# A change to a kernel

A Trainium2 kernel in Tile for eight cores. Each change is traced through the code before it is run; then its result is given, and at the end why.

## The inputs

From the reference program:

~~~python
D_MODEL = 1024
BATCH = 1
SEQ = 512
DEPTH = 1
CHUNK = 64
D_MIX = D_MODEL
D_LRU = D_MIX // 2
D_SGU = D_MIX - D_LRU
LRU_HEADS = 8
LRU_HEAD_DIM = D_LRU // LRU_HEADS
CONV_WIDTH = 4
LRU_C = 8.0
SGU_HEADS = 8
SGU_HEAD_DIM = D_SGU // SGU_HEADS
SGU_BLOCK = 128
N_GROUPS = 4
EXPERTS_PER_GROUP = 8
N_EXPERTS = N_GROUPS * EXPERTS_PER_GROUP
TOP_K = 2
D_EXPERT = D_MODEL // 2
MOE_BLOCK = 512
EPS = 1e-6
kernel_name = "hybrid_rglru_gmlp_hmoe_block"
_drawn_inputs = setup_float32
def setup_float32(seed: int = 0) -> dict:
    key = jax.random.key(0)
    ks = jax.random.split(key, 32)
    f32 = jnp.float32
    L = DEPTH
    nrm = lambda k, shape, scale: jax.random.normal(k, shape, f32) * scale
    gain = lambda k, shape: 1.0 + 0.01 * jax.random.normal(k, shape, f32)
    base = jax.random.uniform(ks[10], (L, D_LRU), f32, 0.9, 0.999) ** (1.0 / LRU_C)
    lru_lambda = jnp.log(base) - jnp.log1p(-base)
    return {
        "x": nrm(ks[0], (BATCH, SEQ, D_MODEL), 1.0),
        "c": nrm(ks[1], (BATCH, D_MODEL), 1.0),
        "ada_w": nrm(ks[2], (L, D_MODEL, 6 * D_MODEL), D_MODEL ** -0.5),
        "ada_b": nrm(ks[3], (L, 6 * D_MODEL), 0.01),
        "norm1_g": gain(ks[4], (L, D_MODEL)),
        "w_in": nrm(ks[5], (L, D_MODEL, 2 * D_MIX), D_MODEL ** -0.5),
        "conv_w": nrm(ks[6], (L, CONV_WIDTH, D_LRU), CONV_WIDTH ** -0.5),
        "conv_b": nrm(ks[7], (L, D_LRU), 0.01),
        "gate_a_w": nrm(ks[8], (L, LRU_HEADS, LRU_HEAD_DIM, LRU_HEAD_DIM), LRU_HEAD_DIM ** -0.5),
        "gate_a_b": nrm(ks[9], (L, D_LRU), 0.01),
        "gate_i_w": nrm(ks[11], (L, LRU_HEADS, LRU_HEAD_DIM, LRU_HEAD_DIM), LRU_HEAD_DIM ** -0.5),
        "gate_i_b": nrm(ks[12], (L, D_LRU), 0.01),
        "lru_lambda": lru_lambda,
        "sgu_ln_g": gain(ks[13], (L, D_SGU)),
        "sgu_ln_b": nrm(ks[14], (L, D_SGU), 0.01),
        "sgu_w": nrm(ks[15], (L, SGU_HEADS, SGU_BLOCK, SGU_BLOCK), SGU_BLOCK ** -0.5),
        "sgu_b": gain(ks[16], (L, SGU_HEADS, SGU_BLOCK)),
        "w_out": nrm(ks[17], (L, D_MIX, D_MODEL), D_MIX ** -0.5),
        "norm2_g": gain(ks[18], (L, D_MODEL)),
        "router_group_w": nrm(ks[19], (L, D_MODEL, N_GROUPS), D_MODEL ** -0.5),
        "router_group_b": nrm(ks[20], (L, N_GROUPS), 0.01),
        "router_expert_w": nrm(ks[21], (L, D_MODEL, N_EXPERTS), D_MODEL ** -0.5),
        "router_expert_b": nrm(ks[22], (L, N_EXPERTS), 0.01),
        "expert_w1": nrm(ks[23], (L, N_EXPERTS, D_MODEL, D_EXPERT), D_MODEL ** -0.5),
        "expert_w3": nrm(ks[24], (L, N_EXPERTS, D_MODEL, D_EXPERT), D_MODEL ** -0.5),
        "expert_w2": nrm(ks[25], (L, N_EXPERTS, D_EXPERT, D_MODEL), D_EXPERT ** -0.5),
        "final_g": gain(ks[26], (D_MODEL,)),
    }
def setup_float32(seed=0):
    import zlib
    import numpy as np
    out = dict(_drawn_inputs(seed))
    spreads = {}
    factors = {'norm1_g': 12.86,
     'conv_b': 28.624,
     'gate_a_b': 64.0,
     'gate_i_b': 195.792,
     'sgu_ln_g': 200.0,
     'sgu_ln_b': 200.0,
     'sgu_b': 64.0,
     'norm2_g': 35.219,
     'router_group_b': 29.417,
     'router_expert_b': 118.173,
     'final_g': 164.374}
    for name, (base, spread) in spreads.items():
        noise = np.random.default_rng([zlib.crc32(name.encode()), seed]).standard_normal(out[name].shape)
        drawn = base * np.exp(spread * noise) if base else spread * noise
        out[name] = __import__('jax').numpy.asarray(drawn.astype(out[name].dtype))
    for name, factor in factors.items():
        out[name] = (out[name] * factor).astype(out[name].dtype)
    return out
def setup_inputs():
    return {k: jnp.asarray(v).astype(jnp.bfloat16) for k, v in setup_float32(0).items()}
~~~

## The kernel

This version passes the check below. Parts that the changes do not touch are left out, as marked.

~~~python
import math
import concourse.bass as bass
from concourse import mybir
BF = mybir.dt.bfloat16
F32 = mybir.dt.float32
ACT = mybir.ActivationFunctionType
OP = mybir.AluOpType
AX = mybir.AxisListType
ENG = mybir.EngineType
EPS = 1e-6
CAP = 72
OFF = 128 - CAP
OV = 2 * CAP - 128
LIM = CAP
YG = 29
HG = 39
def input_shard_spec():
    ax = ("core_a", "core_b", "hbm")
    return {
        "expert_w1": (None, ax, None, None),
        "expert_w3": (None, ax, None, None),
        "expert_w2": (None, ax, None, None),
# ... lines 23 to 26 left out
        "sgu_w": (None, ax, None, None),
        "sgu_b": (None, ax, None),
        "conv_w": (None, None, ax),
        "conv_b": (None, ax),
# ... lines 31 to 36 left out
def kernel(tc, ins, outs):
    nc = tc.nc
    ins = {k: v[tuple(slice(None) for _ in v.shape)] for k, v in ins.items()}
    V, S, G, T = nc.vector, nc.scalar, nc.gpsimd, nc.tensor
    with tc.sbuf_pool(name="sb", bufs=1) as pool, tc.psum_pool(name="ps", bufs=8) as pp:
        def sb(name, shape, dt=F32, tag=None):
            return pool.tile(shape, dt, name=name, tag=tag or name)
        def bank(name, dt=F32):
            return pp.tile([128, 512 if dt == F32 else 1024], dt, name=name, tag="bank")
        loads = []
        g2d = nc.dram_tensor("g2d", [3072], F32)
        g2d = g2d[:]
        def after(i, j):
            tc.add_manual_dep(i.ins, j.ins.name, mybir.DependencyInfo(mybir.DependencyClass.Sync, mybir.DependencyReason.DATA))
        def ld(out, in_, depth=None, eng=None):
            i = (eng or nc.sync).dma_start(out=out, in_=in_)
            if depth:
                if len(loads) >= depth:
                    after(i, loads[-depth])
                loads.append(i)
            return i
# ... lines 58 to 66 left out
        with tc.collective(replica_groups=[list(range(8))],
                           shared_outs=[modA[:], modB[:], statA[:], Yall[:], h2a[0][:], h2a[1][:], Wd[:],
                                        Yr[0][:], Yr[1][:], outA_[:]],
                           sems=13) as cc, \
                tc.manual_schedule(engines={ENG.SP, ENG.PE, ENG.Activation, ENG.DVE, ENG.Pool}):
            def send(i, dst, src, rep=None, rea=None, sizes=None):
                kw = dict(repeat=rep) if rep else dict(rearrange=rea)
                if sizes:
                    kw["sizes"] = sizes
                return cc.remote_dma_broadcast_einops(dst, src, remote_sem=cc.sems[i], **kw)
            def got(i, inc, dst):
                cc.wait_inc(cc.sems[i], inc, acquire=[dst])
            ccol = sb("ccol", [128, 1], BF)
            ld(ccol[:], ins["c"].rearrange("a p -> p a"))
            ada = sb("ada", [128, 6144], BF)
            ld(ada[:, 0:2048], ins["ada_w"][0][:, 0:2048])
            pidS = nc.sync.partition_id()
            xt = sb("xt", [128, 4, 1024], BF)
            xv = ins["x"][0].rearrange("(n p) d -> p n d", p=128)
            ld(xt[:, 0:2], xv[:, 0:2])
            vecs = sb("vecs", [65, 128], BF)
            chv = sb("chv", [8, 64], BF)
            gw = sb("gw", [64, 2, 64], BF)
            sguw = sb("sguw", [128, 128], BF)
            lngb = sb("lngb", [128, 2, 64], BF)
            wr = sb("wr", [128, 8, 36], BF)
            rb = sb("rb", [64, 36], BF)
            def small():
                def l(out, in_):
                    ld(out, in_, eng=nc.gpsimd)
                l(vecs[0:48], ins["ada_b"][0].rearrange("(m p) -> m p", p=128))
                l(vecs[48:56], ins["norm1_g"][0].rearrange("(m p) -> m p", p=128))
                l(vecs[56:64], ins["norm2_g"][0].rearrange("(m p) -> m p", p=128))
            def l_sgub():
                ld(vecs[64:65], ins["sgu_b"][0], eng=nc.gpsimd)
            def small2():
                def l(out, in_):
                    ld(out, in_, eng=nc.gpsimd)
                l(chv[0:4], ins["conv_w"][0])
                for i, n in enumerate(("conv_b", "gate_a_b", "gate_i_b", "lru_lambda")):
                    l(chv[4 + i:5 + i], ins[n])
                l(gw[:, 0], ins["gate_a_w"][0, 0])
                l(gw[:, 1], ins["gate_i_w"][0, 0])
                l(sguw[:], ins["sgu_w"][0, 0])
                l(lngb[:, 0], ins["sgu_ln_g"].broadcast_to([128, 64]))
                l(lngb[:, 1], ins["sgu_ln_b"].broadcast_to([128, 64]))
                l(wr[:, :, 0:4], ins["router_group_w"][0].rearrange("(k p) g -> p k g", p=128))
                l(wr[:, :, 4:36], ins["router_expert_w"][0].rearrange("(k p) g -> p k g", p=128))
                l(rb[:, 0:4], ins["router_group_b"].broadcast_to([64, 4]))
                l(rb[:, 4:36], ins["router_expert_b"].broadcast_to([64, 32]))
            win = sb("win", [128, 8, 4, 64], BF)
            wv = ins["w_in"][0].rearrange("(k p) (q c) -> p k q c", p=128, q=4)
            def winld(k, e, p):
                ld(win[:, k], wv[:, k, :, bass.ds(p * 64, 64)], eng=e)
            for k in (0, 1, 3, 5, 7):
                winld(k, nc.sync, pidS)
            ld(xt[:, 2:4], xv[:, 2:4])
            D = 4
            for i in range(4):
                ld(ada[:, 2048 + 1024 * i:3072 + 1024 * i], ins["ada_w"][0][:, 2048 + 1024 * i:3072 + 1024 * i], D)
            wout = sb("wout", [128, 8, 1024], BF)
            for rr in range(4):
                for h in range(2):
                    wo = ins["w_out"][0, 512 * h:512 * h + 512].rearrange("(r c) d -> c r d", c=64)
                    ld(wout[64 * h:64 * h + 64, 2 * rr:2 * rr + 2], wo[:, 2 * rr:2 * rr + 2], D)
            w1, w3, w2 = {}, {}, {}
            def loadw(e, tag1, tag3, gate=None):
                for dst, name, tag in ((w1, "w1", tag1), (w3, "w3", tag3)):
                    t = sb("%s_%d" % (name, e), [128, 8, 512], BF, tag=tag)
                    src = ins["expert_" + name][0, e].rearrange("(k p) f -> p k f", p=128)
                    for i in range(4):
                        ld(t[:, 2 * i:2 * i + 2], src[:, 2 * i:2 * i + 2], D)
                    dst[e] = t
            for e in range(3):
                loadw(e, "w1_%d" % e, "w3_%d" % e)
            wz = sb("wz", [128, 512], BF)
            V.memset(wz[:], 0.0)
            pw = bank("warm")
            def warm(n):
                for i in range(n):
                    T.matmul(pw[:], wz[:, 0:128], wz[:], start=True, stop=True)
            warm(8)
            S.preload_act_table_set("natural_log_exp_and_others")
            th = sb("th", [128, 1])
            S.activation(th[:], ccol[:], ACT.Exp, scale=-1.0)
            pidA = nc.scalar.partition_id()
            for k in (2, 4, 6):
# ... lines 154 to 174 left out
            V.memset(one8[:], 1.0)
            idb = sb("idb", [128, 128], BF)
            V.tensor_copy(idb[:], idf[:])
            sel16 = sb("sel16", [128, 16])
            V.tensor_reduce(out=sel16[:], in_=idf[:].rearrange("p (a b) -> p b a", b=16), axis=AX.X, op=OP.add)
            V.tensor_copy(selw[:, 48:64], sel16[:])
            V.tensor_scalar(th[:], th[:], 1.0, None, OP.add)
            V.reciprocal(th[:], th[:])
            cond2 = sb("cond2", [128, 2], BF)
# ... lines 184 to 188 left out
            partA = sb("partA", [128, 16])
            V.tensor_reduce(out=partA[:], in_=psmA[:, 0:32].rearrange("p (m t) -> p m t", t=2), axis=AX.X, op=OP.add)
            incA = send(0, modA[:], partA[:], rep="R p f -> S p R f")
            l_sgub()
# ... lines 193 to 196 left out
            for e in range(2):
                G.iota(iof[:, e::2], pattern=[[0, 2], [1 - 2 * e, CAP]], base=-256 + e * (CAP - 1), channel_multiplier=0, allow_small_or_imprecise_dtypes=True)
                G.iota(iov[:, e::2], pattern=[[0, 2], [1 - 2 * e, OV]], base=CAP - 1 if e else OFF, channel_multiplier=0, allow_small_or_imprecise_dtypes=True)
            G.tensor_copy(iot[:], iof[:])
            io8 = sb("io8", [1, 8])
            G.iota(io8[:], pattern=[[64, 8]], base=0, channel_multiplier=0, allow_small_or_imprecise_dtypes=True)
            warm(3)
            xT = sb("xT", [128, 8, 512], BF)
            ssq = sb("ssq", [128, 4])
            rstd = sb("rstd", [128, 4])
            junk = sb("junk", [128, 1024], BF)
            wp2 = sb("wp2", [128, 1024], BF, tag="hs")
            def turnx(nn, k, eng):
                pst = bank("pst", BF)
                for kk in range(2):
                    for n in range(2):
                        T.transpose(pst[:, 256 * kk + 128 * n:256 * kk + 128 * n + 128],
                                    xt[:, 2 * nn + n, 128 * (k + kk):128 * (k + kk) + 128], idb[:])
                eng(xT[:, k:k + 2, 256 * nn:256 * nn + 256], pst[:, 0:512].rearrange("p (a b) -> p a b", a=2))
            def ssqx(nn, n, eng):
                a = ssq[:, 2 * nn + n:2 * nn + n + 1]
                if eng is V:
                    V.scalar_tensor_tensor(wp2[:], xt[:, 2 * nn + n], 1.0, xt[:, 2 * nn + n], OP.mult, OP.mult, accum_out=a)
                else:
                    S.activation(junk[:], xt[:, 2 * nn + n], ACT.Square, accum_out=a)
            def rstdx(nn):
                r = rstd[:, 2 * nn:2 * nn + 2]
                S.activation(r, ssq[:, 2 * nn:2 * nn + 2], ACT.Ln, scale=1.0 / 1024, bias=cst[:, 0:1])
                S.activation(r, r, ACT.Exp, scale=-0.5)
            for k in range(0, 8, 2):
                turnx(0, k, V.tensor_copy if k != 2 else S.copy)
            ssqx(0, 0, S)
            ssqx(0, 1, S)
            psv = bank("psv", BF)
            T.transpose(psv[:, 0:65], vecs[:], idb[0:65, 0:65])
            cv = sb("cv", [128, 65])
            V.tensor_copy(cv[:], psv[:, 0:65])
            warm(4)
            psv2 = bank("psv2", BF)
            ch = sb("ch", [64, 8])
            winf = win[:].rearrange("p k q c -> p k (q c)")
            wp = sb("wp", [128, 2, 8, 256], BF)
            mA = sb("mA", [128, 16])
            sg1 = sb("sg1", [128, 8])
            sh1 = sb("sh1", [128, 8, 2], BF)
            got(0, incA, modA[:])
            V.tensor_reduce(out=mA[:], in_=modA[:].rearrange("p r f -> p f r"), axis=AX.X, op=OP.add)
            V.tensor_add(mA[:], mA[:], cv[:, 0:16])
            V.scalar_tensor_tensor(sg1[:], mA[:, 8:16], 1.0, cv[:, 48:56], OP.add, OP.mult)
            def hi(k):
                if k < 3:
                    V.tensor_scalar(wp[:, 0, k], winf[:, k], sg1[:, k:k + 1], None, OP.mult)
                else:
                    S.activation(wp[:, 0, k], winf[:, k], ACT.Copy, scale=sg1[:, k:k + 1])
            def lo(k):
                V.scalar_tensor_tensor(wp[:, 1, k], winf[:, k], sg1[:, k:k + 1], wp[:, 0, k], OP.mult, OP.subtract)
            def uvmm(k, ns):
                for n in ns:
                    for hl in range(2):
                        T.matmul(psuv[:, 128 * n:128 * n + 128], xT[:, k, 128 * n:128 * n + 128], wp[:, hl, k, 128:256],
                                 start=False, stop=(k == 7 and hl == 1), skip_group_check=True)
            psz = [bank("psz%d" % hf) for hf in range(2)]
            def zmm(k, hf):
                for hl in range(2):
                    T.matmul(psz[hf][:, 0:256], wp[:, hl, k, 0:128], xT[:, k, 256 * hf:256 * hf + 256],
                             start=(k == 0 and hl == 0), stop=(k == 7 and hl == 1))
            psR = bank("psR")
            Rb = sb("Rb", [128, 512])
            def rmm(hf):
                for n in (2 * hf, 2 * hf + 1):
                    T.matmul(psR[:, 128 * n:128 * n + 128], rstd[:, n:n + 1].broadcast_to([128, 128]), idf[:], start=True, stop=True)
            hi(0)
            hi(1)
            lo(0)
            hi(2)
            lo(1)
            lo(2)
            rstdx(0)
            V.tensor_copy(sh1[:, :, 0], mA[:, 0:8])
            V.tensor_sub(sh1[:, :, 1], mA[:, 0:8], sh1[:, :, 0])
            for k in range(8):
                if k >= 3:
                    hi(k)
                    lo(k)
                uvmm(k, (0, 1))
                zmm(k, 0)
                if k == 2:
                    rmm(0)
                if k == 5:
                    T.transpose(psv2[0:64, 0:8], chv[:], idb[0:8, 0:8])
            S.copy(Rb[:, 0:256], psR[:, 0:256])
            V.tensor_copy(ch[:], psv2[0:64, 0:8])
            nsp = sb("nsp", [64, 1])
            ab = sb("ab", [64, 1])
            S.activation(ab[:], ch[:, 7:8], ACT.Abs)
            S.activation(ab[:], ab[:], ACT.Exp, scale=-1.0)
            S.activation(ab[:], ab[:], ACT.Ln, bias=1.0)
            ssqx(1, 0, S)
            ssqx(1, 1, V)
            psb2 = bank("psb2")
            for o in (0, 2):
                for k in range(8):
                    T.matmul(psb2[:, 128 + o:130 + o], winf[:, k, 64 * o:64 * o + 128], sh1[:, k], start=(k == 0), stop=(k == 7))
            rstdx(1)
            bch = sb("bch", [128, 4])
            V.tensor_reduce(out=bch[:, 0:2], in_=psb2[:, 128:132].rearrange("p (a b) -> p a b", a=2), axis=AX.X, op=OP.add)
            swk = sb("swk", [64, 1])
            V.tensor_reduce(out=swk[:], in_=ch[:, 0:4], axis=AX.X, op=OP.add)
            V.tensor_scalar(bch[:, 2:3], bch[:, 0:1], -1.0, None, OP.mult)
            cbias = sb("cbias", [64, 1])
            V.scalar_tensor_tensor(cbias[:], swk[:], bch[0:64, 0:1], ch[:, 4:5], OP.mult, OP.add)
            q = sb("q", [128, 515])
            V.tensor_scalar(q[0:64, 0:3], onesb[0:64, 0:3], bch[0:64, 2:3], None, OP.mult)
# ... lines 310 to 323 left out
            Y = sb("Y", [128, 8, 128], BF)
            Yv = Y[:].rearrange("p s (h t) -> p s h t", h=2)
            H = [slice(0, 256), slice(256, 512)]
            def conv(hf):
                c, o = H[hf], 256 * hf
                V.tensor_mul(q[:, 3 + o:259 + o], psz[hf][:, 0:256], Rb[:, c])
                if hf == 0:
                    turnx(1, 0, S.copy)
                    turnx(1, 2, S.copy)
                S.activation(xc[:, c], q[0:64, 3 + o:259 + o], ACT.Identity, scale=ch[:, 3:4], bias=cbias[:])
                for k in range(3):
                    V.scalar_tensor_tensor(xc[:, c], q[0:64, o + k:o + k + 256], ch[:, k:k + 1], xc[:, c], OP.mult, OP.add)
            def geluz(hf):
                c, o = H[hf], 256 * hf
                S.activation(gg[:, c], q[64:128, 3 + o:259 + o], ACT.Gelu_apprx_tanh, bias=bch[64:128, 0:1])
            psgt = [None, None]
            def gatemm(hf):
                c = H[hf]
                psgt[hf] = bank("psgate")
                T.matmul(psgt[hf][0:64, 0:256], gw[:, 0], xcb[:, c], start=True, stop=True)
                T.matmul(psgt[hf][0:64, 256:512], gw[:, 1], xcb[:, c], start=True, stop=True)
            def gatetanh(hf):
                c = H[hf]
                S.activation(tr[:, c], psgt[hf][0:64, 0:256], ACT.Tanh, scale=0.5, bias=hb[:, 0:1])
                S.activation(ti[:, c], psgt[hf][0:64, 256:512], ACT.Tanh, scale=0.5, bias=hb[:, 1:2])
            ys = sb("ys", [128, 2, 4, 128], BF)
            G.memset(ys[:, :, :, 0:64], 0.0)
# ... lines 351 to 369 left out
            U, W = slice(0, 64), slice(64, 128)
# ... lines 371 to 422 left out
            partB = sb("partB", [128, 32])
            V.tensor_reduce(out=partB[:], in_=psmB[:, 0:64].rearrange("p (m t) -> p m t", t=2), axis=AX.X, op=OP.add)
            incB = send(2, modB[:], partB[:], rep="R p f -> S p R f")
            S.preload_act_table_set("sqrt_and_others")
# ... lines 427 to 429 left out
            V.tensor_scalar(mul[:, H[0]], mul[:, H[0]], 1.0, None, OP.min)
            S.activation(mul[:, H[0]], mul[:, H[0]], ACT.Sqrt, scale=-0.25, bias=cst[0:64, 1:2])
            V.scalar_tensor_tensor(ti[:, H[1]], ti[:, H[1]], 1.0, xc[:, H[1]], OP.add, OP.mult)
            for n in range(4):
                if n == 2:
                    V.tensor_scalar(mul[:, H[1]], mul[:, H[1]], 1.0, None, OP.min)
                    S.activation(mul[:, H[1]], mul[:, H[1]], ACT.Sqrt, scale=-0.25, bias=cst[0:64, 1:2])
                V.tensor_scalar(vh[:, n], uv[:, n, W], mom[:, 0, n:n + 1], var[:, n:n + 1], OP.subtract, OP.mult)
            vhl = sb("vhl", [128, 2, 256], BF)
# ... lines 439 to 445 left out
            V.tensor_mul(mul[:, H[1]], mul[:, H[1]], ti[:, H[1]])
            V.tensor_tensor_scan(hs[:, H[0]], av[:, H[0]], mul[:, H[0]], 0.0, OP.mult, OP.add)
            G.tensor_mul(gg[:, H[0]], hs[:, H[0]], gg[:, H[0]])
            V.tensor_mul(ug[:], ug[:], pss[:, 0:256].rearrange("p (a b) -> p a b", a=4))
# ... lines 450 to 453 left out
            for hl in range(2):
                for n in range(4):
                    T.transpose(psy[hl][:, 128 * n:128 * n + 128], ys[:, hl, n], idb[:])
            V.tensor_tensor_scan(hs[:, H[1]], av[:, H[1]], mul[:, H[1]], hs[:, 255:256], OP.mult, OP.add)
            gv = [gg[:, H[hf]].rearrange("p (s t) -> p s t", s=4) for hf in range(2)]
            S.copy(Yv[0:64, 0:4, 0], gv[0])
            G.tensor_sub(Yv[0:64, 0:4, 1], gv[0], Yv[0:64, 0:4, 0])
            S.copy(Yv[64:128, :, 0], psy[0][64:128, 0:512].rearrange("p (s t) -> p s t", s=8))
            V.tensor_mul(gg[:, H[1]], hs[:, H[1]], gg[:, H[1]])
            S.copy(Yv[64:128, :, 1], psy[1][64:128, 0:512].rearrange("p (s t) -> p s t", s=8))
            V.tensor_copy(Yv[0:64, 4:8, 0], gv[1])
            iY = V.tensor_sub(Yv[0:64, 4:8, 1], gv[1], Yv[0:64, 4:8, 0])
            incY = send(3, Yall[:], Y[:], rea="R p S f -> S p R f")
            S.preload_act_table_set("natural_log_exp_and_others")
            got(2, incB, modB[:])
            mB = sb("mB", [128, 32])
            V.tensor_reduce(out=mB[:], in_=modB[:].rearrange("p r f -> p f r"), axis=AX.X, op=OP.add)
            after(loads[YG], V.tensor_add(mB[:], mB[:], cv[:, 16:48]))
            sg2 = sb("sg2", [128, 8])
            V.scalar_tensor_tensor(sg2[:], mB[:, 16:24], 1.0, cv[:, 56:64], OP.add, OP.mult)
            mBh = sb("mBh", [128, 32, 2], BF)
            V.tensor_copy(mBh[:, :, 0], mB[:])
            V.tensor_sub(mBh[:, :, 1], mB[:], mBh[:, :, 0])
            warm(4)
            psrb = bank("psrb")
            for k in range(8):
                for hl in range(2):
                    T.matmul(psrb[0:64, 0:36], mBh[:, 8 + k, hl:hl + 1].broadcast_to([128, 64]), wr[:, k],
                             start=(k == 0 and hl == 0), stop=(k == 7 and hl == 1))
            rbias = sb("rbias", [64, 36])
            V.tensor_add(rbias[:], psrb[0:64, 0:36], rb[:])
            got(3, incY, Yall[:])
            x2T = sb("x2T", [128, 8, 64], tag="av")
            tb = sb("tb", [128, 2, 8, 64], BF, tag="ti")
            sq = sb("sq", [128, 8, 64], BF)
            x2b = sb("x2b", [128, 2, 8, 64], BF, tag="Rb")
            h2 = [sb("h2_%d" % h, [64, 512], BF) for h in range(2)]
            psx = [bank("psx%d" % pc) for pc in range(4)]
            pslg = bank("pslg")
            psh = bank("psh", BF)
            for pc in range(4):
                for m in (2 * pc, 2 * pc + 1):
                    for r in range(8):
                        for hl in range(2):
                            T.matmul(psx[pc][:, 64 * (m % 2):64 * (m % 2) + 64], wout[:, r, 128 * m:128 * m + 128],
                                     Yall[:, r, 64 * hl:64 * hl + 64], start=(r == 0 and hl == 0), stop=(r == 7 and hl == 1))
            for pc in range(5):
                ms = slice(2 * pc, 2 * pc + 2)
                if pc < 4:
                    for m in (2 * pc, 2 * pc + 1):
                        V.scalar_tensor_tensor(x2T[:, m], psx[pc][:, 64 * (m % 2):64 * (m % 2) + 64], mB[:, m:m + 1], xTo[:, m], OP.mult, OP.add)
                    for m in (2 * pc, 2 * pc + 1):
                        S.activation(tb[:, 0, m], x2T[:, m], ACT.Copy, scale=sg2[:, m:m + 1])
                    S.activation(sq[:, ms], x2T[:, ms], ACT.Square)
                if pc:
                    for m in (2 * pc - 2, 2 * pc - 1):
# ... lines 510 to 513 left out
            for pc in range(4):
                for m in range(2 * pc, 2 * pc + 2):
                    T.matmul(pslg[0:64, 64:65], sq[:, m], onesb[:, 0:1], start=(m == 0), stop=(m == 7), skip_group_check=True)
                for m in range(2 * pc, 2 * pc + 2):
                    T.transpose(psh[0:64, 128 * m:128 * m + 128], tb[:, 0, m], idb[:])
                for k in range(2 * pc, 2 * pc + 2):
                    for hl in range(2):
                        T.matmul(pslg[0:64, 0:36], tb[:, hl, k], wr[:, k], start=False, stop=(k == 7 and hl == 1), skip_group_check=True)
            rs2 = sb("rs2", [64, 1])
            S.activation(rs2[:], pslg[0:64, 64:65], ACT.Ln, scale=1.0 / 1024, bias=cst[0:64, 0:1])
            S.activation(rs2[:], rs2[:], ACT.Exp, scale=-0.5)
            lg = sb("lg", [64, 36])
            V.scalar_tensor_tensor(lg[:], pslg[0:64, 0:36], rs2[:], rbias[:], OP.mult, OP.add)
            iH = S.activation(h2[0][:], psh[0:64, 0:512], ACT.Copy, scale=rs2[:])
            incH = [None, None]
            incH[0] = send(4, h2a[0][:], h2[0][:], rep="R (j p) f -> S (R p) j f", sizes=dict(p=16))
# ... lines 530 to 532 left out
            w2[0] = sb("w2_0", [128, 4, 1024], BF, tag="ada")
            w2[1] = sb("w2_1", [128, 4, 1024], BF, tag="wout")
            fg = sb("fg", [64, 1024], BF)
            ld(fg[:], ins["final_g"].unsqueeze(0).broadcast_to([64, 1024]))
            for h in range(2):
                for e in (2, 3, 0, 1):
                    src = ins["expert_w2"][0, e].rearrange("(k p) f -> p k f", p=128)
                    for i in range(2):
                        ld(w2[e][:, 2 * i:2 * i + 2, 512 * h:512 * h + 512], src[:, 2 * i:2 * i + 2, 512 * h:512 * h + 512], D)
            psf = [bank("psf%d" % h) for h in range(3)]
            gm = sb("gm", [64, 1])
            V.tensor_reduce(out=gm[:], in_=lg[:, 0:4], axis=AX.X, op=OP.max)
            gsel = sb("gsel", [64, 4])
            V.tensor_scalar(gsel[:], lg[:, 0:4], gm[:], 1.0, OP.is_ge, OP.subtract)
            ml = sb("ml", [64, 4, 8])
            V.scalar_tensor_tensor(ml[:], gsel[:].unsqueeze(2).broadcast_to([64, 4, 8]), 1e30,
                                   lg[:, 4:36].rearrange("p (g e) -> p g e", g=4), OP.mult, OP.add)
            mlf = ml[:].rearrange("p g e -> p (g e)")
            ngm = sb("ngm", [64, 1])
            V.tensor_scalar(ngm[:], gm[:], -1.0, None, OP.mult)
            t8 = sb("t8", [64, 8])
            V.max(t8[:], mlf)
            eg = sb("eg", [64, 4])
            den = sb("den", [64, 1])
            S.activation(eg[:], lg[:, 0:4], ACT.Exp, bias=ngm[:], accum_out=den[:])
            nt1 = sb("nt1", [64, 1])
            V.tensor_scalar(nt1[:], t8[:, 0:1], -1.0, None, OP.mult)
            ex = sb("ex", [64, 32])
            S.activation(ex[:], mlf, ACT.Exp, bias=nt1[:])
            e2 = sb("e2", [64, 1])
            V.scalar_tensor_tensor(ex[:], mlf, t8[:, 1:2], ex[:], OP.is_ge, OP.mult, accum_out=e2[:])
            V.tensor_mul(den[:], e2[:], den[:])
            V.reciprocal(den[:], den[:])
            Ws = sb("Ws", [64, 8, 4])
            iW = V.tensor_scalar(Ws[:], ex[:].rearrange("p (s e) -> p s e", s=8), den[:], None, OP.mult)
            incW = send(6, Wd[:], Ws[:], rea="R (j p) S f -> S (R p) j f", sizes=dict(p=16))
            S.activation(h2[1][:], psh[0:64, 512:1024], ACT.Copy, scale=rs2[:])
            incH[1] = send(5, h2a[1][:], h2[1][:], rep="R (j p) f -> S (R p) j f", sizes=dict(p=16))
            S.preload_act_table_set("silu_and_others")
            after(loads[HG], iW)
            for m in range(8):
                for hl in range(2):
                    for rows, p in ((slice(0, 64), 0),) if m < 4 else ((slice(0, 32), 1), (slice(32, 64), 2)):
                        T.matmul(psf[p][rows, 128 * (m % 4):128 * (m % 4) + 128], x2b[:, hl, m, rows], idb[:], start=(m % 4 == 0 and hl == 0), stop=False, skip_group_check=True)
            warm(9)
            got(6, incW, Wd[:])
            Mb = sb("Mb", [128, 4, 4], BF)
            V.tensor_scalar(Mb[:], Wd[:], 0.0, None, OP.is_gt)
# ... lines 581 to 589 left out
            posf = pos[:].rearrange("p j e -> p (j e)")
            V.scalar_tensor_tensor(posf, Mf, -256.0, psp[:, 0:16], OP.mult, OP.add)
            P = sb("P", [128, 4, 4, CAP], BF)
            for j in range(4):
# ... lines 594 to 599 left out
            for e in range(2):
                V.tensor_scalar(lim[:, e::2], cnt[:, 17 - e:20:2], float(CAP), -1.0, OP.min, OP.mult)
            V.tensor_scalar(lim[:], lim[:], 128.0, float(LIM), OP.add, OP.min)
            kept = sb("kept", [128, 4, 4])
            V.tensor_tensor(kept[:], cnt[:, 0:16].rearrange("p (j e) -> p j e", j=4), lim[:].unsqueeze(1).broadcast_to([128, 4, 4]), OP.is_lt)
# ... lines 605 to 609 left out
            V.tensor_reduce(out=nrf[:, 0:1], in_=over[0:1], axis=AX.X, op=OP.max)
            V.scalar_tensor_tensor(io8[:], io8[:], nrf[:, 0:1], one8[:], OP.is_lt, OP.mult, accum_out=nrf[:, 1:2])
            nri = sb("nri", [1, 1], mybir.dt.int32)
            V.tensor_scalar(nri[:], nrf[:, 1:2], 4.0, None, OP.mult)
# ... lines 614 to 622 left out
            def win_(e):
                o = 128 * (e // 2) + OFF * (e % 2)
                return slice(o, o + CAP)
            XT = sb("XT", [128, 8, 256], BF, tag="wp")
            def gath(k, j, psg):
                for e in range(4):
                    T.matmul(psg[:, win_(e)], h2a[k // 4][:, j, 128 * (k % 4):128 * (k % 4) + 128], P[:, j, e],
                             start=(j == 0 and e == 0), stop=(j == 3), skip_group_check=True)
            def gout(k, psg):
                if k % 2:
                    V.tensor_scalar(XT[:, k], psg[:, 0:256], mB[:, 8 + k:9 + k], None, OP.add)
                else:
                    S.activation(XT[:, k], psg[:, 0:256], ACT.Identity, bias=mB[:, 8 + k:9 + k])
# ... lines 636 to 649 left out
            for e in range(4):
# ... lines 651 to 660 left out
                if e == 0:
                    PT = sb("PT", [128, 2, 512], BF, tag="gg")
# ... lines 663 to 675 left out
            with tc.If(nr > 0):
# ... lines 677 to 698 left out
                with tc.For_i(0, nr, 1) as i:
                    e = i % 4
                    pe = posx[:, :, bass.ds(e, 1)]
                    for n, t in (("w1", wf[0]), ("w3", wf[1]), ("w2", wf[2])):
                        nc.sync.dma_start(out=t[:].rearrange("p (k f) -> p k f", k=4 if n == "w2" else 8),
                                          in_=ins["expert_" + n][0, bass.ds(e, 1)].rearrange("o (k p) f -> p (o k) f", p=128))
                    V.tensor_tensor(Pf, io64[:].unsqueeze(1).broadcast_to([128, 4, 64]), pe.broadcast_to([128, 4, 64]), OP.is_equal)
                    V.tensor_tensor(Pwf, Pf, Wd[:, :, bass.ds(e, 1)].broadcast_to([128, 4, 64]), OP.mult)
# ... lines 707 to 711 left out
                    for k in range(8):
                        T.transpose(pt[:, 64 * k:64 * k + 64], Xf[:, 128 * k:128 * k + 128], idb[0:64, 0:64])
                    for j in range(4):
                        T.transpose(pt[0:64, 512 + 128 * j:640 + 128 * j], Pwf[:, j], idb[:])
                    V.tensor_copy(fA[:, 0:512], pt[:, 0:512])
                    V.tensor_copy(PTf, pt[0:64, 512:1024])
# ... lines 718 to 722 left out
                    for fc in range(4):
                        T.transpose(pt[:, 64 * fc:64 * fc + 64], af[:, 128 * fc:128 * fc + 128], idb[0:64, 0:64])
                    V.tensor_copy(atf, pt[:, 0:256])
                    for h, ps in ((0, pf1), (1, pf3)):
# ... lines 727 to 735 left out
            yT = yy[:, 0:2048].rearrange("p (k c) -> p k c", k=8)
            ye = yy[:, 2048:4096].rearrange("p (s d) -> p s d", s=2)
            Yp = [sb("Yp0", [128, 1, 4, 512], BF, tag="w1_1"), sb("Yp1", [128, 2, 4, 256], BF, tag="w3_1")]
            GR = [(0, 0, 0, 4), (1, 0, 4, 2), (1, 1, 6, 2)]
            def down(ms):
                ps2 = [bank("ps2") for m in ms]
                for es in ((0, 1, 2), (3,)):
                    for m, ps in zip(ms, ps2):
                        for e in es:
                            for fc in range(4):
                                T.matmul(ps[:, win_(e)], w2[e][:, fc, 128 * m:128 * m + 128], at[e][:, fc],
                                         start=(e == 0 and fc == 0), stop=(fc == 3), skip_group_check=True)
                for m, ps in zip(ms, ps2):
                    if m in (1, 3):
                        V.tensor_scalar(yT[:, m], ps[:, 0:256], mB[:, 24 + m:25 + m], None, OP.mult)
                    else:
                        S.activation(yT[:, m], ps[:, 0:256], ACT.Copy, scale=mB[:, 24 + m:25 + m])
            def turn(g):
                _, _, m0, nm = GR[g]
                for s in range(2):
                    pst2 = bank("pst2", BF)
                    for m in range(nm):
                        T.transpose(pst2[:, 128 * m:128 * m + 128], yT[:, m0 + m, 128 * s:128 * s + 128], idb[:])
                    (V.tensor_copy if s % 2 and g != 2 else S.copy)(ye[:, s, 128 * m0:128 * (m0 + nm)], pst2[:, 0:128 * nm])
            sent = {}
            def sendR(sem, g, js):
                h, x, _, _ = GR[g]
                sent[sem] = (send(sem, Yr[h][:, x, js], Yp[h][:, x, js], rea="R (S p) j f -> S (R p) j f", sizes=dict(p=16)), Yr[h][:, x, js])
            def comb(g, js):
                h, x, m0, nm = GR[g]
                c = slice(128 * m0, 128 * (m0 + nm))
                for j in js:
                    psc = bank("psc")
                    act = g == 2 and j % 2 == 0
                    for s in range(2):
                        T.matmul(psc[:, 0:128 * nm], PT[:, s, 128 * j:128 * j + 128], ye[:, s, c], start=(s == 0), stop=(s == 1 and not act))
                    if act:
                        T.matmul(psc[:, 0:128 * nm], idb[:], Yov[:, j, c], start=False, stop=True)
                        S.copy(Yp[h][:, x, j], psc[:, 0:128 * nm])
                    else:
                        V.tensor_add(Yp[h][:, x, j], psc[:, 0:128 * nm], Yov[:, j, c])
                    if g == 2 and j % 2:
                        sendR(11 + j // 2, 2, slice(j - 1, j + 1))
                if g < 2 and js[-1] == 3:
                    sendR(7 + g, g, slice(0, 4))
            down((0, 1))
# ... lines 782 to 794 left out
            comb(2, range(4))
            R2 = [slice(0, 32), slice(32, 64)]
            fs = sb("fs", [64, 3])
            xo = sb("xo", [64, 1024], tag="xo")
            ob = sb("ob", [128, 512], BF)
            incO = []
            def sums(sem, p, rows, c, js):
                inc, dst = sent[sem]
                got(sem, inc, dst)
                n, w = len(js), rows.stop - rows.start
                for j in range(n):
                    T.matmul(psf[p][rows, c], selw[:, 48 - 16 * j:48 - 16 * j + w], dst[:, js[j]], start=False, stop=(j == n - 1), skip_group_check=True)
            sums(7, 0, slice(0, 64), slice(0, 512), range(4))
            S.activation(junk[0:64, 0:512], psf[0][0:64], ACT.Square, accum_out=fs[:, 0:1])
            V.tensor_scalar(fs[:, 0:1], fs[:, 0:1], 1.0 / 1024, EPS, OP.mult, OP.add)
            V.tensor_mul(xo[:, 0:512], psf[0][0:64], fg[:, 0:512])
            C0, C1 = slice(0, 256), slice(256, 512)
            for i in range(2):
                r = R2[i]
                inc, dst = sent[8]
                if not i:
                    got(8, inc, dst)
                for j in range(2):
                    T.matmul(psf[1 + i][r, C0], selw[:, 48 - 16 * j:80 - 16 * j], dst[:, 2 * i + j], start=False, stop=(j == 1), skip_group_check=True)
            for i in range(2):
                sums(11 + i, 1 + i, R2[i], C1, range(2))
            def early(i):
                r = R2[i]
                S.activation(junk[r, C0], psf[1 + i][r, C0], ACT.Square, accum_out=fs[r, 1:2])
                V.scalar_tensor_tensor(fs[r, 1:2], fs[r, 1:2], 1.0 / 1024, fs[r, 0:1], OP.mult, OP.add)
                V.tensor_mul(xo[r, 512:768], psf[1 + i][r, C0], fg[r, 512:768])
            for i in range(2):
                r, f = R2[i], fs[R2[i], 2:3]
                early(i)
                S.activation(junk[r, C1], psf[1 + i][r, C1], ACT.Square, accum_out=f)
                V.tensor_mul(xo[r, 768:1024], psf[1 + i][r, C1], fg[r, 768:1024])
                S.activation(f, f, ACT.Ln, scale=1.0 / 1024, bias=fs[r, 1:2])
                S.activation(f, f, ACT.Exp, scale=-0.5)
                S.activation(ob[64 * i:64 * i + 32], xo[r, 0:512], ACT.Copy, scale=f)
                V.tensor_scalar(ob[64 * i + 32:64 * i + 64], xo[r, 512:1024], f, None, OP.mult)
                incO.append(send(9 + i, outA[i], ob[64 * i:64 * i + 64], rep="R p f -> S p R f"))
            ov = outs[0][0].rearrange("(r i t) (h f) -> i h t r f", r=8, i=2, h=2)
            for i in range(2):
                got(9 + i, incO[i], outA[i])
                for h in range(2):
                    nc.sync.dma_start(out=ov[i, h], in_=outA_[64 * i + 32 * h:64 * i + 32 * h + 32])
~~~

## The check

Each version is built for the chip and then run in the instruction-level simulator with its race detector on. The run must end, and the outputs must be finite and agree with the reference within bounds. A version can fail by a data race, a semaphore race, a deadlock, NaN or inf, wrong values, a read of memory that it has not written, or a refusal by the build. The simulator fills memory that was never written with NaN and refuses most reads of bytes that still belong to an earlier tile. Tile gives a tile its slot at its first write; tiles of one tag take their slots in the order in which the code first writes them, while other ready work may be reordered; a deadlock over slots is found when the kernel is built.

## Change 1, to the kernel above

~~~diff
--- before.py
+++ after.py
@@ -84,7 +84,8 @@
             xt = sb("xt", [128, 4, 1024], BF)
             xv = ins["x"][0].rearrange("(n p) d -> p n d", p=128)
             ld(xt[:, 0:2], xv[:, 0:2])
-            vecs = sb("vecs", [65, 128], BF)
+            vecs = sb("vecs", [64, 128], BF)
+            sgub = sb("sgub", [1, 128], BF)
             chv = sb("chv", [8, 64], BF)
             gw = sb("gw", [64, 2, 64], BF)
             sguw = sb("sguw", [128, 128], BF)
@@ -98,7 +99,7 @@
                 l(vecs[48:56], ins["norm1_g"][0].rearrange("(m p) -> m p", p=128))
                 l(vecs[56:64], ins["norm2_g"][0].rearrange("(m p) -> m p", p=128))
             def l_sgub():
-                ld(vecs[64:65], ins["sgu_b"][0], eng=nc.gpsimd)
+                ld(sgub[:], ins["sgu_b"][0], eng=nc.gpsimd)
             def small2():
                 def l(out, in_):
                     ld(out, in_, eng=nc.gpsimd)
@@ -228,9 +229,9 @@
             ssqx(0, 0, S)
             ssqx(0, 1, S)
             psv = bank("psv", BF)
-            T.transpose(psv[:, 0:65], vecs[:], idb[0:65, 0:65])
+            T.transpose(psv[:, 0:64], vecs[:], idb[0:64, 0:64])
             cv = sb("cv", [128, 65])
-            V.tensor_copy(cv[:], psv[:, 0:65])
+            V.tensor_copy(cv[:, 0:64], psv[:, 0:64])
             warm(4)
             psv2 = bank("psv2", BF)
             ch = sb("ch", [64, 8])
@@ -284,8 +285,10 @@
                     rmm(0)
                 if k == 5:
                     T.transpose(psv2[0:64, 0:8], chv[:], idb[0:8, 0:8])
+                    T.transpose(psv2[:, 8:9], sgub[:], idb[0:1, 0:1])
             S.copy(Rb[:, 0:256], psR[:, 0:256])
             V.tensor_copy(ch[:], psv2[0:64, 0:8])
+            V.tensor_copy(cv[:, 64:65], psv2[:, 8:9])
             nsp = sb("nsp", [64, 1])
             ab = sb("ab", [64, 1])
             S.activation(ab[:], ch[:, 7:8], ACT.Abs)
@@ -482,6 +485,7 @@
                              start=(k == 0 and hl == 0), stop=(k == 7 and hl == 1))
             rbias = sb("rbias", [64, 36])
             V.tensor_add(rbias[:], psrb[0:64, 0:36], rb[:])
+            warm(2)
             got(3, incY, Yall[:])
             x2T = sb("x2T", [128, 8, 64], tag="av")
             tb = sb("tb", [128, 2, 8, 64], BF, tag="ti")
@@ -548,17 +552,17 @@
             V.scalar_tensor_tensor(ml[:], gsel[:].unsqueeze(2).broadcast_to([64, 4, 8]), 1e30,
                                    lg[:, 4:36].rearrange("p (g e) -> p g e", g=4), OP.mult, OP.add)
             mlf = ml[:].rearrange("p g e -> p (g e)")
-            ngm = sb("ngm", [64, 1])
-            V.tensor_scalar(ngm[:], gm[:], -1.0, None, OP.mult)
             t8 = sb("t8", [64, 8])
             V.max(t8[:], mlf)
-            eg = sb("eg", [64, 4])
-            den = sb("den", [64, 1])
-            S.activation(eg[:], lg[:, 0:4], ACT.Exp, bias=ngm[:], accum_out=den[:])
             nt1 = sb("nt1", [64, 1])
             V.tensor_scalar(nt1[:], t8[:, 0:1], -1.0, None, OP.mult)
             ex = sb("ex", [64, 32])
             S.activation(ex[:], mlf, ACT.Exp, bias=nt1[:])
+            ngm = sb("ngm", [64, 1])
+            V.tensor_scalar(ngm[:], gm[:], -1.0, None, OP.mult)
+            eg = sb("eg", [64, 4])
+            den = sb("den", [64, 1])
+            S.activation(eg[:], lg[:, 0:4], ACT.Exp, bias=ngm[:], accum_out=den[:])
             e2 = sb("e2", [64, 1])
             V.scalar_tensor_tensor(ex[:], mlf, t8[:, 1:2], ex[:], OP.is_ge, OP.mult, accum_out=e2[:])
             V.tensor_mul(den[:], e2[:], den[:])
@@ -756,7 +760,7 @@
                     pst2 = bank("pst2", BF)
                     for m in range(nm):
                         T.transpose(pst2[:, 128 * m:128 * m + 128], yT[:, m0 + m, 128 * s:128 * s + 128], idb[:])
-                    (V.tensor_copy if s % 2 and g != 2 else S.copy)(ye[:, s, 128 * m0:128 * (m0 + nm)], pst2[:, 0:128 * nm])
+                    (V.tensor_copy if s % 2 else S.copy)(ye[:, s, 128 * m0:128 * (m0 + nm)], pst2[:, 0:128 * nm])
             sent = {}
             def sendR(sem, g, js):
                 h, x, _, _ = GR[g]
@@ -818,20 +822,27 @@
                     T.matmul(psf[1 + i][r, C0], selw[:, 48 - 16 * j:80 - 16 * j], dst[:, 2 * i + j], start=False, stop=(j == 1), skip_group_check=True)
             for i in range(2):
                 sums(11 + i, 1 + i, R2[i], C1, range(2))
-            def early(i):
+            for i in range(2):
                 r = R2[i]
                 S.activation(junk[r, C0], psf[1 + i][r, C0], ACT.Square, accum_out=fs[r, 1:2])
                 V.scalar_tensor_tensor(fs[r, 1:2], fs[r, 1:2], 1.0 / 1024, fs[r, 0:1], OP.mult, OP.add)
-                V.tensor_mul(xo[r, 512:768], psf[1 + i][r, C0], fg[r, 512:768])
             for i in range(2):
                 r, f = R2[i], fs[R2[i], 2:3]
-                early(i)
+                if not i:
+                    V.tensor_mul(xo[r, 512:768], psf[1 + i][r, C0], fg[r, 512:768])
                 S.activation(junk[r, C1], psf[1 + i][r, C1], ACT.Square, accum_out=f)
-                V.tensor_mul(xo[r, 768:1024], psf[1 + i][r, C1], fg[r, 768:1024])
+                if not i:
+                    V.tensor_mul(xo[r, 768:1024], psf[1 + i][r, C1], fg[r, 768:1024])
                 S.activation(f, f, ACT.Ln, scale=1.0 / 1024, bias=fs[r, 1:2])
                 S.activation(f, f, ACT.Exp, scale=-0.5)
-                S.activation(ob[64 * i:64 * i + 32], xo[r, 0:512], ACT.Copy, scale=f)
-                V.tensor_scalar(ob[64 * i + 32:64 * i + 64], xo[r, 512:1024], f, None, OP.mult)
+                o = ob[64 * i:64 * i + 32]
+                if i:
+                    S.activation(o, xo[r, 0:512], ACT.Copy, scale=f)
+                    V.scalar_tensor_tensor(ob[64 * i + 32:64 * i + 64], psf[1 + i][r], f, fg[r, 512:1024], OP.mult, OP.mult)
+                else:
+                    S.activation(o[:, C0], xo[r, C0], ACT.Copy, scale=f)
+                    V.tensor_scalar(ob[64 * i + 32:64 * i + 64], xo[r, 512:1024], f, None, OP.mult)
+                    V.tensor_scalar(o[:, C1], xo[r, C1], f, None, OP.mult)
                 incO.append(send(9 + i, outA[i], ob[64 * i:64 * i + 64], rep="R p f -> S p R f"))
             ov = outs[0][0].rearrange("(r i t) (h f) -> i h t r f", r=8, i=2, h=2)
             for i in range(2):
~~~

### Trace

1. Inventory of the hunks.
- (a) `vecs` shrinks to [64,128]; new tile `sgub` [1,128] bf16 under its own tag.
- (b) `l_sgub` loads into `sgub[:]`.
- (c) The first transpose takes 64 rows; only `cv[:, 0:64]` is filled there.
- (d) At `k == 5` a second transpose writes `psv2[:, 8:9]`, and `cv[:, 64:65]` is copied from it.
- (e) `warm(2)` is added before `got(3, ...)`, writing bank `pw`.
- (f) `ngm`, `eg` and `den` move below `ex`.
- (g) `turn`: for g=2, s=1 the copy moves from ScalarE to VectorE.
- (h) The tail: `early` is dissolved, `ob` rows are written by other engines, and the second half reads `psf[2]` directly.

2. Hunks (a) and (b). `sgu_b` has the spec `(None, ax, None)` over eight cores, so `ins["sgu_b"][0]` is [1,128], equal to `sgub[:]`. The rows of `vecs` are written as 0:48, 48:56 and 56:64, which fill all 64 rows now transposed. Does the load disturb the `loads` list that `loads[YG]` and `loads[HG]` index? `ld` appends only under `if depth:`, and this call passes none, so the indices hold. Growth is 256 bytes per partition; the total cannot be formed because allocations are left out.

3. Hunk (c). `T.transpose(psv[:, 0:64], vecs[:], idb[0:64, 0:64])`: input [64,128], identity [64,64], output [128,64], bf16 in and out. `cv[:, 0:64]` receives all 64 columns. Column 64 stays unwritten until (d), so its readers matter.

4. Who reads `cv` between its creation and the new copy? The printed reads are `cv[:, 0:16]` and `cv[:, 48:56]`; both lie in 0:64. No left-out line falls between `cv = sb(...)` and `V.tensor_copy(cv[:, 64:65], ...)`: the gaps before are 184 to 188 and 193 to 196, the next is 310 to 323. Later printed reads are `cv[:, 16:48]` and `cv[:, 56:64]`. The consumer of column 64 is in left-out lines, all of them after the write, so NaN there is ruled out.

5. Hunk (d), legality. `sgub[:]` starts at partition 0 with K=1; `idb[0:1, 0:1]` is [1,1] with value 1; the output is [128,1]. Element 8 of bf16 is byte 16, a 4-byte boundary. The Trainium skill's PSUM page says a 2-byte transpose writes 4-byte words and pairs a last slot without a partner with zero. So slot 8 is right and slot 9 becomes zero; nothing reads slot 9. Columns 0 to 7 occupy bytes 0 to 15 and are not hit. Such a transpose clears bits, not data, so the eight columns of `chv` survive, and nothing accumulates in `psv2`. The VectorE copy reads one PSUM operand and writes fp32 to SBUF, which is legal.

6. Could (d) wait for ever? PE at k=5 needs the `sgub` load. That load is issued on Pool after `send(0, ...)`, whose source `partA` is reduced earlier in the code. VectorE has already passed `got(0, incA, ...)`, which follows those instructions. No instruction after k=5 is needed for the load. Slots: `psv2` still takes its bank at the `chv` transpose, with no new bank first written between the two copies. The order of first writes is unchanged, so no slot cycle appears.

7. Hunk (e). `pw` is allocated once and is still used by the later `warm(9)`; its writer is PE alone, with `start=True, stop=True`. The two matmuls read `wz`, memset at the start. No bank is added, and the semaphore wait after them keeps its increment.

8. Hunk (f). VectorE makes `t8`, `nt1`, `ngm`. ScalarE runs `ex` from `nt1`, then `eg` from `ngm`, writing `den`. VectorE then reads `ex` into `e2` and multiplies `den`. Every source is written above its read: `gm` above all of them, `lg` before that. Each tile has its own tag. The values are those of the old order.

9. Hunk (g). For g=2, nm=2, the s=1 copy moves 256 columns of `pst2` to `ye[:, 1, 768:1024]`. VectorE may read PSUM and write SBUF. The release of that `pst2` stays at the same place in the code, merely on another engine. Could another engine create a cycle? VectorE reaches it in code order, after transposes that PE issues before it; their source `yT` comes from `down`, earlier still. The call site is left out, but the order within `turn` is printed and consistent.

10. Hunk (h), first loop. i=0: Square over `psf[1][0:32, 0:256]` into `fs[0:32, 1:2]`, then scaled and added to `fs[0:32, 0:1]`. i=1: the same with `psf[2][32:64]`. The rows are disjoint, and `fs[:, 0:1]` was finished for all 64 rows.

11. Second loop, i=0. `xo[0:32, 512:768]` and `xo[0:32, 768:1024]` are both written before `V.tensor_scalar(ob[32:64], xo[r, 512:1024], ...)`. `o` is `ob[0:32]`: ScalarE writes columns 0:256, VectorE 256:512, together 512. The left factors `xo[0:32, 0:512]` come from the earlier product with `psf[0]`. `send` reads `ob[0:64]` after both engines.

12. Second loop, i=1. `xo[32:64, 512:1024]` is no longer written; is it read? The only right-half source is now `psf[2][32:64] * f * fg[32:64, 512:1024]`. All 512 columns of those rows were accumulated, through C0 and C1. Shapes are [32,512] throughout, output `ob[96:128]`. There is one PSUM tensor; `f` and `fg` both start at partition 32. The product equals the old one up to fp32 rounding.

13. Bank conflict in (h)? In i=0, VectorE reads C0 of `psf[1]` near a ScalarE Square of C1 in the same bank and quadrant. The PSUM page of the Trainium skill counts reads against reads as collisions, but Tile serializes any same-bank pair of two engines within a tensor. In i=1 the VectorE read needs `f`, which ScalarE produces after its Squares of `psf[2]`; that data dependence orders them.

14. Weighing. No fault was found. The riskiest new access is the late read of `psv2[:, 8:9]` into `cv[:, 64:65]`; it is closed by the transpose of `sgub[:]` at `k == 5` and by the absence of any column-64 reader before the copy. The remaining doubt lies in the builder's treatment of the [1,128] transpose and in left-out lines. The forecast is a pass.

Verdict before the run: it passes the check (chance of passing: 90 in 100).

### Result

The version passed the check.

## Why change 1 passed

A near version was refused by the build:

~~~text
AssertionError: scalar_tensor_tensor: in0 and in1 cannot both be in PSUM; an instruction reads at most one non-scalar input from PSUM (copy one to SBUF first)
~~~

From that version to this one:

~~~diff
--- before.py
+++ after.py
@@ -824,10 +824,9 @@
                 sums(11 + i, 1 + i, R2[i], C1, range(2))
             for i in range(2):
+                r = R2[i]
+                S.activation(junk[r, C0], psf[1 + i][r, C0], ACT.Square, accum_out=fs[r, 1:2])
+                V.scalar_tensor_tensor(fs[r, 1:2], fs[r, 1:2], 1.0 / 1024, fs[r, 0:1], OP.mult, OP.add)
+            for i in range(2):
                 r, f = R2[i], fs[R2[i], 2:3]
-                if i:
-                    V.scalar_tensor_tensor(junk[r, 512:768], psf[1 + i][r, C0], 1.0, psf[1 + i][r, C0], OP.mult, OP.mult, accum_out=fs[r, 1:2])
-                else:
-                    S.activation(junk[r, C0], psf[1 + i][r, C0], ACT.Square, accum_out=fs[r, 1:2])
-                V.scalar_tensor_tensor(fs[r, 1:2], fs[r, 1:2], 1.0 / 1024, fs[r, 0:1], OP.mult, OP.add)
                 if not i:
                     V.tensor_mul(xo[r, 512:768], psf[1 + i][r, C0], fg[r, 512:768])
~~~

The place where this change could most easily have broken is the sum of squares over the third quarter of each output row. The near version ran, for `i` = 1, `V.scalar_tensor_tensor(junk[r, 512:768], psf[1 + i][r, C0], 1.0, psf[1 + i][r, C0], OP.mult, OP.mult, accum_out=fs[r, 1:2])`. Both tensor inputs are slices of `psf[2]`, and the build refused it with "in0 and in1 cannot both be in PSUM".

This version takes the square for both halves with `S.activation(junk[r, C0], psf[1 + i][r, C0], ACT.Square, accum_out=fs[r, 1:2])`, which has a single tensor input. The new vector product, `V.scalar_tensor_tensor(ob[64 * i + 32:64 * i + 64], psf[1 + i][r], f, fg[r, 512:1024], OP.mult, OP.mult)`, also keeps the rule: only `psf[1 + i][r]` is in PSUM, `fg` comes from `sb`, and `f` is a pointer scalar from `fs`, also in SBUF.

The rule comes from the message and agrees with the Trainium skill's PSUM page: a VectorE instruction may take at most one tensor input from PSUM, and given two, trn2 reads the second as zeros without an error. On a chip the refused form would therefore likely give a wrong sum (not run).

The trace in hindsight. Step 12 applied the deciding rule, by counting "There is one PSUM tensor" in the new vector product, which the diff from the near version leaves unchanged. Step 10 described the ScalarE square correctly but did not test it against the one-PSUM-input rule, which is where the near version failed.

Step 6 is false in "VectorE has already passed `got(0, incA, ...)`": `got` declares a count and executes nothing. What waits is the later `V.tensor_reduce` that reads `modA`. Its conclusion about the `sgub` load stands. Step 7 makes the same slip when it calls `got(3, ...)` "the semaphore wait": the later reads of `Yall` wait, and its conclusion stands too.

Step 14 ranked the late copy of `psv2[:, 8:9]` highest. The pass settles its doubt about the builder's treatment of the [1,128] transpose, and shows that the left-out reader of column 64 meets no unwritten data in the simulator. Steps 4 and 9 rested partly on left-out lines: the reader of column 64 and the call of `turn`.

To carry over. When an elementwise operation or a square moves to VectorE, count its tensor inputs in PSUM, with the same slice used twice counting as two; pointer scalars do not count.
